# A change to a kernel

A Trainium2 kernel in raw Bass for eight cores. Each change is traced through the code before it is run; then its result is given, and at the end why.

## The inputs

From the reference program:

~~~python
D_MODEL = 1024
BATCH = 1
SEQ = 1024
DEPTH = 1
MIX_WIDTH = D_MODEL
ATTN_WIDTH = MIX_WIDTH // 2
POOL_WIDTH = MIX_WIDTH - ATTN_WIDTH
N_DIFF_HEADS = 4
DIFF_HEAD_DIM = ATTN_WIDTH // N_DIFF_HEADS // 2
DIFF_V_DIM = 2 * DIFF_HEAD_DIM
POOL_WINDOWS = (2, 4, 8, 16)
N_POOL_GROUPS = len(POOL_WINDOWS)
POOL_GROUP_DIM = POOL_WIDTH // N_POOL_GROUPS
IN_WIDTH = 3 * ATTN_WIDTH + POOL_WIDTH
FF_MULTIPLE = 256
D_FF = ((8 * D_MODEL + 3 * FF_MULTIPLE - 1) // (3 * FF_MULTIPLE)) * FF_MULTIPLE
Q_BLOCK = 128
NORM_EPS = 1e-5
kernel_name = "hymba_diffattn_multiscale_pool_block"
_drawn_inputs = setup_inputs
def setup_inputs(seed: int = 0) -> dict:
    key = jax.random.key(seed)
    ks = jax.random.split(key, 14)
    f32 = jnp.float32
    def nrm(k, shape, fan_in):
        return jax.random.normal(k, shape, f32) * (fan_in ** -0.5)
    def gain(k, shape):
        return 1.0 + 0.02 * jax.random.normal(k, shape, f32)
    return {
        "x": jax.random.normal(ks[0], (BATCH, SEQ, D_MODEL), f32),
        "norm1_g": gain(ks[1], (DEPTH, D_MODEL)),
        "w_in": nrm(ks[2], (DEPTH, D_MODEL, IN_WIDTH), D_MODEL),
        "lam_qk": 0.1 * jax.random.normal(ks[3], (DEPTH, 4, DIFF_HEAD_DIM), f32),
        "subln_g": gain(ks[4], (DEPTH, DIFF_V_DIM)),
        "pool_w": nrm(ks[5], (DEPTH, N_POOL_GROUPS, POOL_GROUP_DIM, POOL_GROUP_DIM), POOL_GROUP_DIM),
        "pool_scale": gain(ks[6], (DEPTH, POOL_WIDTH)),
        "w_out": nrm(ks[7], (DEPTH, MIX_WIDTH, D_MODEL), MIX_WIDTH),
        "norm2_g": gain(ks[8], (DEPTH, D_MODEL)),
        "w_gate": nrm(ks[9], (DEPTH, D_MODEL, D_FF), D_MODEL),
        "w_up": nrm(ks[10], (DEPTH, D_MODEL, D_FF), D_MODEL),
        "w_down": nrm(ks[11], (DEPTH, D_FF, D_MODEL), D_FF),
        "final_g": gain(ks[12], (D_MODEL,)),
    }
def setup_inputs(seed=0):
    import zlib
    import numpy as np
    out = dict(_drawn_inputs(seed))
    spreads = {}
    factors = {'lam_qk': 8.0, 'subln_g': 5.884, 'pool_scale': 5.288, 'norm2_g': 5.004, 'final_g': 2.894}
    for name, (base, spread) in spreads.items():
        noise = np.random.default_rng([zlib.crc32(name.encode()), seed]).standard_normal(out[name].shape)
        drawn = base * np.exp(spread * noise) if base else spread * noise
        out[name] = __import__('jax').numpy.asarray(drawn.astype(out[name].dtype))
    for name, factor in factors.items():
        out[name] = (out[name] * factor).astype(out[name].dtype)
    return out
~~~

## The kernel

This version passes the check below. Parts that the changes do not touch are left out, as marked.

~~~python
import math
from contextlib import ExitStack
import numpy as np
import concourse.bass as bass
from concourse import mybir
F32 = mybir.dt.float32
F32R = mybir.dt.float32r
ALU = mybir.AluOpType
ACT = mybir.ActivationFunctionType
CORES = 8
P = 128
BANK = 512
KIB = 1024
SEQ = D = 1024
HD = 64
H = G = 4
FF = 2816
NT = SEQ // P
KD = D // P
HALF = SEQ // 2
ATTN = H * P
POOL_WINDOWS = (2, 4, 8, 16)
NORM_EPS = 1e-5
LAMBDA_INIT = 0.8 - 0.6 * math.exp(-0.3 * 0)
SCALE = HD ** -0.5
MASKED = -1.0e30
HIGHEST = 3.0e38
DMA_SCRATCH = 1024
RUNS = 4
RUN = P // RUNS
STRETCH = SEQ // RUNS
HALO = max(POOL_WINDOWS)
SEEN = HALO + RUN
OWN = RUNS * SEEN
OTILE = OWN // 2
SPLIT = 6
FC = 256
NCH = FF // FC
FB = FC // P
GU_SLOTS, DN_SLOTS, DN_HIGH = 5, 4, 3
def hybrid_block(nc, x_all, x_first, x_cols, x_own, x_res, w_q, w_k012, w_k3, w_v, w_u, w_out, w_gu, w_dn, g1_col, g2, gf, lam,
                 subln_col, pool_w, pscale_col, q_pos, inv_count, out):
    with ExitStack() as ctx:
        def sem(name):
            return ctx.enter_context(nc.semaphore(name))
        def at(name, offset, shape, dt=F32):
            return nc.alloc_sbuf_tensor_at(name, [P, *shape], dt, offset=offset)
        RA = 2 * KIB
        RB = RA + 64 * KIB
        RC = RB + 64 * KIB
        RD = RC + 32 * KIB
        RE = RD + 28 * KIB
        RF = RE + 16 * KIB
# ... lines 54 to 89 left out
        x2 = at("x2", RD + 24 * KIB, [D])
# ... lines 91 to 96 left out
        h2n = at("h2n", RE, [D])
        h2T_hi = at("h2T_hi", RE + 4 * KIB, [KD, P], F32R)
        h2T_lo = at("h2T_lo", RE + 8 * KIB, [KD, P], F32R)
        y_out = at("y_out", RE + 12 * KIB, [D])
        mask = at("mask", RF, [SEQ])
        g2_row = at("g2_row", RF, [D])
        gf_row = at("gf_row", RF, [D])
        rs_row = at("rs_row", RF + 4 * KIB, [SEQ])
        counts = at("counts", RF + 4 * KIB, [P])
# ... lines 106 to 110 left out
        ident = at("ident", RF + 14 * KIB, [P])
        small = [RF + 14 * KIB + 512]
        def tiny(name, n):
            offset, small[0] = small[0], small[0] + 32 * -(-n // 8)
            return at(name, offset, [n])
        g1c, pscale, sub_gain = tiny("g1c", KD), tiny("pscale", G), tiny("sub_gain", 2)
        qpos, mhalf = tiny("qpos", 2), tiny("mhalf", NT)
        lam_sum, lam_exp, neg_lam = tiny("lam_sum", 2), tiny("lam_exp", 2), tiny("neg_lam", 2)
        ones, rs_o = tiny("ones", 2), tiny("rs_o", OWN)
# ... lines 120 to 124 left out
        ss_2, ms_2, rs_2 = tiny("ss_2", 2), tiny("ms_2", 2), tiny("rs_2", 2)
        ss_3, ms_3, rs_3 = tiny("ss_3", 3), tiny("ms_3", 3), tiny("rs_3", 2)
        gu_at = [RC, RB, RB + 16 * KIB, RA, RA + 16 * KIB]
        dn_at = [RB + 56 * KIB, RB + 48 * KIB, RA + 32 * KIB, RA + 40 * KIB]
        gu_hi_at = [RB + 32 * KIB, RD]
        dn_hi_at = [RD + 16 * KIB, RA + 48 * KIB, RA + 56 * KIB]
        gu_raw = [at(f"gu_raw{i}", o, [KD, 2 * FC]) for i, o in enumerate(gu_at)]
# ... lines 132 to 136 left out
        PS = ctx.enter_context(nc.psum_tensor("PS", [P, 8, BANK], F32))
        def bank(b):
            return PS[:, b, :]
        K_BANK = {(0, 0): 0, (0, 1): 1, (1, 0): 2, (1, 1): 3, (2, 0): 4, (2, 1): 5, (3, 0): 4, (3, 1): 5}
        SX_BANK, SO_BANK, RS_BANK, S_BANK, T_BANK = 7, 6, 7, 0, 6
        Q_BANK = (7, 6, 7, 6)
        U_BANK = (4, 5, 0, 2)
        Y_BANK, AT_BANK, A_BANK, H2_BANK, GU_BANK, FT_BANK = 7, 6, 2, 6, 2, 4
        WARM_BANK = 7
        def sum_col(t, n=1):
            return bank(SX_BANK)[:, t:t + n] if t < 4 else bank(SO_BANK)[:, 2 + t:2 + t + n]
        def k_done(h, half):
            return 2 * h + half + 1
        WK_PARTS = (slice(0, 1), slice(1, 2), slice(2, 4), slice(4, 6), slice(6, 8))
        WK_PART_OF = (0, 1, 2, 2, 3, 3, 4, 4)
        WK3 = len(WK_PARTS)
        WO_PARTS = (slice(4, 6), slice(0, 2), slice(2, 4), slice(6, 8))
        WO_AFTER = {0: (0,), 2: (1, 2), 4: (3,), 6: ()}
        OUT_PARTS = (slice(0, 640), slice(640, D))
        LAST_PARTS = (slice(0, HALF), slice(HALF, HALF + 256), slice(HALF + 256, D))
        LAST_BANKS = (0, 6, 7)
        def last_product(i):
            return bank(LAST_BANKS[i])[:, 0:LAST_PARTS[i].stop - LAST_PARTS[i].start]
        def runs(ap):
            return ap.rearrange("p (r n) -> p r n", r=RUNS)
        def u_cols(g):
            return slice(HALO - POOL_WINDOWS[g], SEEN)
# ... lines 164 to 171 left out
        x2_here, g2_here, gf_here = sem("x2_here"), sem("g2_here"), sem("gf_here")
# ... lines 173 to 186 left out
        s_mm, s_read, exp_done, att_ready = sem("s_mm"), sem("s_read"), sem("exp_done"), sem("att_ready")
# ... lines 188 to 190 left out
        sq_a, sq_a_v, ms_a_ready, pow_a, an_ready, at_mm, at_hi, at_lo = (
            sem("sq_a"), sem("sq_a_v"), sem("ms_a_ready"), sem("pow_a"), sem("an_ready"), sem("at_mm"), sem("at_hi"), sem("at_lo"))
        wo_hi, wo_lo, o_mm = sem("wo_hi"), sem("wo_lo"), sem("o_mm")
        x2_ready, sq_2, pow_2, h2_ready = sem("x2_ready"), sem("sq_2"), sem("pow_2"), sem("h2_ready")
        h2_mm, h2_hi, h2_lo = sem("h2_mm"), sem("h2_hi"), sem("h2_lo")
        gu_hi, gu_lo, dn_hi, dn_lo = sem("gu_hi"), sem("gu_lo"), sem("dn_hi"), sem("dn_lo")
        gu_mm, silu_done, gated_ready, ft_mm, act_hi_ready, act_lo_ready = (
            sem("gu_mm"), sem("silu_done"), sem("gated_ready"), sem("ft_mm"), sem("act_hi_ready"), sem("act_lo_ready"))
        d_mm, right_sum, y_sum, y_gain, sq_3, pow_3, out_done = (
            sem("d_mm"), sem("right_sum"), sem("y_sum"), sem("y_gain"), sem("sq_3"), sem("pow_3"), sem("out_done"))
        y_ready = [sem(f"y_ready{i}") for i in range(2)]
        def halves(i):
            return slice(i * HALF, (i + 1) * HALF)
        def block_cols(i):
            return slice(i * P, (i + 1) * P)
        def xt_part(n):
            return (0, halves(n)) if n < 2 else (n - 1, slice(0, SEQ))
        block = ctx.enter_context(nc.Block())
        @block.sync
        def _(sp):
            def load_xt(n):
                k, cols = xt_part(n)
                sp.dma_start(xT_raw[:, k, cols], x_first[n] if k == 0 else x_cols[k - 1]).then_inc(xt_here[n], 16)
            def load_wk(i):
                ks = WK_PARTS[i]
                sp.dma_start(wk_raw[:, ks, :], w_k012[ks].rearrange("k p n -> p k n")).then_inc(wk_here[i], 16)
            def load_x(t):
                sp.dma_start(xn[:, :, t, :], x_all[t * P:(t + 1) * P, :].rearrange("p (i n) -> p i n", i=2)).then_inc(x_here[t], 16)
            def load_wq(h):
                sp.dma_start(wq[:, h, :, :], w_q[h]).then_inc(wq_here[h], 16)
# ... lines 221 to 226 left out
            for i in range(2, 5):
                load_wk(i)
                load_xt(2 * i - 1)
                load_xt(2 * i)
            sp.dma_start(xo[:, :, :], x_own).then_inc(xo_here, 16)
            load_wq(0)
            sp.dma_start(qpos[:, 0:1], q_pos).then_inc(qpos_here, 16)
            load_wq(1)
            sp.dma_start(lam_in[:, :, :], lam).then_inc(consts_here, 16)
            sp.dma_start(sub_gain[:, 1:2], subln_col).then_inc(consts_here, 16)
            sp.dma_start(wk3_raw[:, :, :], w_k3).then_inc(wk_here[WK3], 16)
            for t in range(4):
                load_x(t)
# ... lines 240 to 242 left out
                load_x(t)
            sp.dma_start(inv_cnt[:, :, :], inv_count).then_inc(inv_here, 16)
            sp.dma_start(pscale[:, :], pscale_col).then_inc(pool_here, 16)
            sp.dma_start(pw[:, :, :], pool_w).then_inc(pool_here, 16)
            for g in range(G):
                sp.wait_ge(q_mm, g + 1)
                sp.dma_start(wu[g][:, :, :], w_u[g]).then_inc(wu_here[g], 16)
            sp.wait_ge(k_mm, 2 * H)
            for t in range(SPLIT, NT):
                load_x(t)
            def load_wo(i):
                sp.dma_start(wo_raw[:, WO_PARTS[i], :], w_out[WO_PARTS[i].start // 2]).then_inc(wo_here[i], 16)
            def load_wv(i):
                ks = slice(2 * i, 2 * i + 2)
                sp.wait_ge(u_mm, i + 1)
                sp.dma_start(wv[:, ks, :], w_v[i]).then_inc(wv_here[i], 16)
            load_wo(0)
            for i in range(4):
# ... lines 261 to 263 left out
            load_wo(3)
            def load_gu(c):
                if c >= GU_SLOTS:
                    sp.wait_ge(gu_mm, c - GU_SLOTS + 1)
                for i in range(2):
                    ks = slice(4 * i, 4 * i + 4)
                    sp.dma_start(gu_raw[c % GU_SLOTS][:, ks, :], w_gu[c, i]).then_inc(gu_here[c % GU_SLOTS][i], 16)
            def load_dn(c):
                if c >= DN_SLOTS:
                    sp.wait_ge(d_mm, c - DN_SLOTS + 1)
                sp.dma_start(dn_raw[c % DN_SLOTS][:, :, :], w_dn[c]).then_inc(dn_here[c % DN_SLOTS], 16)
            sp.wait_ge(s_read, 2 * H)
            sp.dma_start(g2_row[:, :], g2).then_inc(g2_here, 16)
            sp.wait_ge(t_mm, 2 * H)
            load_gu(0)
            sp.wait_ge(y_mm, 1)
            load_dn(0)
            sp.wait_ge(z_mm, KD // 2)
            load_gu(1)
            sp.wait_ge(z_mm, KD)
            sp.dma_start(x2[:, :], x_res).then_inc(x2_here, 16)
            load_gu(2)
            load_dn(1)
            sp.wait_ge(o_mm, 2)
            for c in range(2, NCH):
                if c + 1 < NCH:
                    load_gu(c + 1)
                load_dn(c)
                if c == 2:
                    sp.wait_ge(h2_ready, 2)
                    sp.dma_start(gf_row[:, :], gf).then_inc(gf_here, 16)
            sp.wait_ge(y_ready[0], 1)
            sp.dma_start(out[:, OUT_PARTS[0]], y_out[:, OUT_PARTS[0]]).then_inc(out_done, 16)
            sp.wait_ge(out_done, 32)
        @block.gpsimd
        def _(gp):
            chain = [0]
            def link(ins):
                chain[0] += 1
                ins.then_inc(poolc, 1)
                gp.wait_ge(poolc, chain[0])
            nc.gpsimd.iota(counts[:, :], pattern=[[37, P]], base=1, channel_multiplier=61,
                           allow_small_or_imprecise_dtypes=True).then_inc(counts_set, 1)
            link(nc.gpsimd.memset(ident[:, :], 0.0))
            nc.gpsimd.affine_select(out=ident[:, :], in_=ident[:, :], compare_op=ALU.not_equal, fill=1.0,
                                    base=0, pattern=[[-1, P]], channel_multiplier=1).then_inc(ident_set, 1)
            nc.gpsimd.memset(ones[:, :], 1.0).then_inc(ones_set, 1)
            nc.gpsimd.iota(kpos[:, :], pattern=[[1, SEQ]], base=0, channel_multiplier=0,
                           allow_small_or_imprecise_dtypes=True).then_inc(kpos_set, 1)
            nc.gpsimd.memset(mhalf[:, :], -0.5).then_inc(mhalf_set, 1)
            gp.wait_ge(mhalf_set, 1)
            def root_x(i):
                ts = slice(4 * i, 4 * i + 4)
                gp.wait_ge(ms_x_ready, i + 1)
                nc.gpsimd.tensor_tensor(rs_x[:, ts], ms_x[:, ts], mhalf[:, 0:4], ALU.pow).then_inc(pow_x, 1)
            root_x(0)
            root_x(1)
            gp.wait_ge(ms_o_ready, 1)
            nc.gpsimd.tensor_tensor(rs_c[0:OTILE, :], ms_o[0:OTILE, :], mhalf[0:OTILE, 0:2], ALU.pow).then_inc(pow_o, 1)
            gp.wait_ge(ms_a_ready, 1)
            nc.gpsimd.tensor_tensor(sc_a[:, :], ms_a[:, :], mhalf[:, 0:H], ALU.pow).then_inc(pow_a, 1)
            def root_parts(parts, ready, ss, ms, rs, done):
                gp.wait_ge(ready, 1)
                link(nc.gpsimd.tensor_scalar(ms[:, 0:1], ss[:, 0:1], NORM_EPS, None, ALU.add))
                for i in range(1, parts):
                    gp.wait_ge(ready, i + 1)
                    link(nc.gpsimd.tensor_tensor(ms[:, i:i + 1], ms[:, i - 1:i], ss[:, i:i + 1], ALU.add))
                nc.gpsimd.tensor_tensor(rs[:, 0:1], ms[:, parts - 1:parts], mhalf[:, 0:1], ALU.pow).then_inc(done, 1)
            root_parts(2, sq_2, ss_2, ms_2, rs_2, pow_2)
            root_parts(len(LAST_PARTS), sq_3, ss_3, ms_3, rs_3, pow_3)
        @block.scalar
        def _(act):
            nc.scalar.preload_act_table_set("natural_log_exp_and_others")
            def high_wk(i):
                ks = WK_PARTS[i]
                act.wait_ge(wk_here[i], 16)
                nc.scalar.copy(wk_high[:, ks, :], wk_raw[:, ks, :]).then_inc(wk_hi, 1)
            def high_wk3():
                act.wait_ge(wk_here[WK3], 16)
                nc.scalar.copy(wk3_high[:, :, :], wk3_raw[:, :, :]).then_inc(wk_hi, 1)
            def high_xt(n):
                k, cols = xt_part(n)
                act.wait_ge(xt_here[n], 16)
                nc.scalar.activation(xT_hi[:, k, cols], xT_raw[:, k, cols], ACT.Copy, scale=g1c[:, k:k + 1]).then_inc(xt_hi, 1)
            def square_xt(k):
                nc.scalar.activation(sq[k][:, :], xT_raw[:, k, :], ACT.Square).then_inc(sq_x, 1)
            def high_h(t):
                act.wait_ge(x_here[t], 16)
                act.wait_ge(pow_x, t // 4 + 1)
                nc.scalar.activation(xn_hi[:, :, t, :], xn[:, :, t, :], ACT.Copy, scale=rs_x[:, t:t + 1]).then_inc(hn_hi, 1)
            def late_h(t):
                act.wait_ge(x_here[t], 16)
                act.wait_ge(pow_x, t // 4 + 1)
                nc.scalar.activation(xn[:, :, t, :], xn[:, :, t, :], ACT.Copy, scale=rs_x[:, t:t + 1]).then_inc(hn_late, 1)
            def copy_rs(i):
                act.wait_ge(rs_mm, i + 1)
                nc.scalar.copy(rs_row[:, halves(i)], bank(RS_BANK)).then_inc(rs_row_ready, 1)
            def copy_rs_own():
                act.wait_ge(ro_mm, 1)
                nc.scalar.copy(rs_o[:, :], bank(SO_BANK)[:, 0:OWN]).then_inc(rs_o_ready, 1)
            def exps(h):
                for r in range(2):
                    i = 2 * h + r
                    act.wait_ge(s_read, i + 1)
                    nc.scalar.activation(prob[:, h % 2, r, :], prob[:, h % 2, r, :], ACT.Exp, bias=nbias[:, i:i + 1],
                                         scale=-1.0, accum_out=lsum[:, i:i + 1]).then_inc(exp_done, 1)
# ... lines 370 to 379 left out
            def high_y():
                act.wait_ge(y_mm, 1)
                act.wait_ge(pool_here, 32)
                for g in range(G):
                    nc.scalar.activation(mix_hi[:, H + g, :], bank(Y_BANK)[:, block_cols(g)], ACT.Copy,
                                         scale=pscale[:, g:g + 1]).then_inc(y_hi, 1)
# ... lines 386 to 434 left out
            def high_wo(i):
                act.wait_ge(wo_here[i], 16)
                if i == 3:
                    act.wait_ge(y_mm, 1)
                nc.scalar.copy(wo_high[:, WO_PARTS[i], :], wo_raw[:, WO_PARTS[i], :]).then_inc(wo_hi, 1)
            def high_gu(c, i):
                ks = slice(4 * i, 4 * i + 4)
                act.wait_ge(gu_here[c % GU_SLOTS][i], 16 * (c // GU_SLOTS + 1))
                if c < 2:
                    act.wait_ge(z_mm, KD // 2 if (c, i) == (0, 0) else KD)
                else:
                    act.wait_ge(gu_mm, c - 1)
                nc.scalar.copy(gu_high[c % 2][:, ks, :], gu_raw[c % GU_SLOTS][:, ks, :]).then_inc(gu_hi, 1)
# ... lines 448 to 457 left out
            def high_dn(c):
                act.wait_ge(dn_here[c % DN_SLOTS], 16 * (c // DN_SLOTS + 1))
                if c == 0:
                    act.wait_ge(z_mm, KD)
                elif c < DN_HIGH:
                    act.wait_ge(o_mm, 2)
                else:
                    act.wait_ge(d_mm, c - DN_HIGH + 1)
                nc.scalar.copy(dn_high[c % DN_HIGH][:, :, :], dn_raw[c % DN_SLOTS][:, :, :]).then_inc(dn_hi, 1)
            high_gu(0, 1)
            act.wait_ge(a_mm, 1)
            for h in range(2):
                nc.scalar.activation(a_n[:, h, :], bank(A_BANK + h)[:, 0:P], ACT.Square,
                                     accum_out=ss_a[:, h:h + 1]).then_inc(sq_a, 1)
            high_gu(1, 0)
            act.wait_ge(at_mm, 1)
            nc.scalar.activation(mix_hi[:, 0:H, :], bank(AT_BANK).rearrange("p (h c) -> p h c", c=P), ACT.Copy,
                                 scale=sub_gain[:, 0:1]).then_inc(at_hi, 1)
            high_gu(1, 1)
            def high_h2(i):
                act.wait_ge(h2_mm, i + 1)
                nc.scalar.copy(h2T_hi[:, 4 * i:4 * i + 4, :],
                               bank(H2_BANK + i).rearrange("p (n c) -> p n c", c=P)).then_inc(h2_hi, 1)
            def square_x2(i):
                act.wait_ge(x2_ready, i + 1)
                nc.scalar.activation(y_out[:, halves(i)], x2[:, halves(i)], ACT.Square, scale=D ** -0.5,
                                     accum_out=ss_2[:, i:i + 1]).then_inc(sq_2, 1)
            high_h2(0)
            square_x2(0)
            square_x2(1)
            high_h2(1)
            high_dn(0)
            act.wait_ge(pow_2, 1)
            def silu(c):
                act.wait_ge(gu_mm, c + 1)
                if c >= 2:
                    act.wait_ge(gated_ready, c - 1)
                nc.scalar.activation(silu_g[:, c % 2, :], bank(GU_BANK + c % 2)[:, 0:FC], ACT.Silu,
                                     scale=rs_2[:, 0:1]).then_inc(silu_done, 1)
            def high_act(c):
                act.wait_ge(ft_mm, c + 1)
                if c >= 2:
                    act.wait_ge(d_mm, c - 1)
                nc.scalar.copy(act_hi[:, c % 2, :], bank(FT_BANK + c % 2)[:, 0:FC]).then_inc(act_hi_ready, 1)
            for c in range(NCH):
                silu(c)
# ... lines 504 to 508 left out
                if c + 1 < NCH:
                    high_dn(c + 1)
            high_act(NCH - 1)
            for i, cols in enumerate(LAST_PARTS):
                act.wait_ge(y_sum, i + 1)
                nc.scalar.activation(h2n[:, cols], x2[:, cols], ACT.Square, scale=D ** -0.5,
                                     accum_out=ss_3[:, i:i + 1]).then_inc(sq_3, 1)
            act.wait_ge(pow_3, 1)
            act.wait_ge(y_gain, len(LAST_PARTS))
            nc.scalar.activation(y_out[:, OUT_PARTS[1]], y_out[:, OUT_PARTS[1]], ACT.Copy, scale=rs_3[:, 0:1]).then_inc(y_ready[1], 1)
            act.wait_ge(y_ready[1], 1)
            nc.scalar.dma_start(out[:, OUT_PARTS[1]], y_out[:, OUT_PARTS[1]]).then_inc(out_done, 16)
        @block.vector
        def _(ve):
            chain = [0]
            def link(ins):
                chain[0] += 1
                ins.then_inc(dvec, 1)
                ve.wait_ge(dvec, chain[0])
            def low_wk(i):
                ks = WK_PARTS[i]
                ve.wait_ge(wk_hi, i + 1)
                nc.vector.tensor_tensor(wk_low[:, ks, :], wk_raw[:, ks, :], wk_high[:, ks, :].bitcast(F32),
                                        ALU.subtract).then_inc(wk_lo, 1)
            def low_wk3():
                ve.wait_ge(wk_hi, WK3 + 1)
                nc.vector.tensor_tensor(wk3_low[:, :, :], wk3_raw[:, :, :], wk3_high[:, :, :].bitcast(F32),
                                        ALU.subtract).then_inc(wk_lo, 1)
# ... lines 537 to 544 left out
            def low_h(t):
                ve.wait_ge(hn_hi, t + 1)
                nc.vector.scalar_tensor_tensor(out=xn_lo[:, :, t, :], in0=xn[:, :, t, :], scalar=rs_x[:, t:t + 1],
                                               in1=xn_hi[:, :, t, :].bitcast(F32), op0=ALU.mult,
                                               op1=ALU.subtract).then_inc(hn_lo, 1)
            def add_squares(k):
                ve.wait_ge(sq_x, k + 1)
                if k > 1:
                    ve.wait_ge(sum_x, k - 1)
                nc.vector.tensor_tensor(sq[0][:, :], sq[0][:, :], sq[k][:, :], ALU.add).then_inc(sum_x, 1)
            def scaled_kt(h, half):
                ve.wait_ge(k_mm, k_done(h, 1 if h == 2 else half))
                ve.wait_ge(rs_row_ready, half + 1)
                nc.vector.tensor_tensor(kT[h, half][:, :], bank(K_BANK[h, half]), rs_row[:, halves(half)],
                                        ALU.mult).then_inc(kt_ready, 1)
            def scaled_q(first, last):
                ve.wait_ge(q_mm, last + 1)
                ve.wait_ge(rs_o_ready, 1)
                for h in range(first, last + 1):
                    nc.vector.tensor_tensor(runs(qT[:, h, :]), runs(bank(Q_BANK[h])[:, block_cols(h)]),
                                            runs(rs_o[:, :])[:, :, HALO:SEEN], ALU.mult).then_inc(qt_ready, 1)
            def scaled_u(g):
                ve.wait_ge(u_mm, g + 1)
                b, i = divmod(g, 2)
                seen = u_cols(g)
                nc.vector.tensor_tensor(runs(uT[b][:, i, :])[:, :, seen], runs(bank(U_BANK[g])[:, 0:OWN])[:, :, seen],
                                        runs(rs_o[:, :])[:, :, seen], ALU.mult).then_inc(u_ready, 1)
# ... lines 572 to 607 left out
            def low_t(h):
                for b in range(2):
                    n = min(SPLIT - 4 * b, 4)
                    ve.wait_ge(t_hi, 3 * h + (3 if b else 1))
                    blocks = bank(T_BANK + b).rearrange("p (n c) -> p n c", c=P)[:, 0:n, :]
                    nc.vector.tensor_tensor(attT_lo[:, 4 * b:4 * b + n, h, :], blocks,
                                            attT_hi[:, 4 * b:4 * b + n, h, :].bitcast(F32), ALU.subtract).then_inc(t_lo, 1)
# ... lines 615 to 641 left out
            def mean_squares(i):
                ve.wait_ge(sx_mm, i + 1)
                if i == 1:
                    ve.wait_ge(so_mm, 1)
                nc.vector.tensor_scalar(ms_x[:, 4 * i:4 * i + 4], sum_col(4 * i, 4), 1.0 / D, NORM_EPS, ALU.mult,
                                        ALU.add).then_inc(ms_x_ready, 1)
# ... lines 648 to 704 left out
            def low_wo(i):
                ve.wait_ge(wo_hi, i + 1)
                nc.vector.tensor_tensor(wo_low[:, WO_PARTS[i], :], wo_raw[:, WO_PARTS[i], :],
                                        wo_high[:, WO_PARTS[i], :].bitcast(F32), ALU.subtract).then_inc(wo_lo, 1)
            def low_gu(c, i):
                ks = slice(4 * i, 4 * i + 4)
                ve.wait_ge(gu_hi, 2 * c + i + 1)
                nc.vector.tensor_tensor(gu_low[c % GU_SLOTS][:, ks, :], gu_raw[c % GU_SLOTS][:, ks, :],
                                        gu_high[c % 2][:, ks, :].bitcast(F32), ALU.subtract).then_inc(gu_lo, 1)
            def low_y():
                ve.wait_ge(y_hi, G)
                for g in range(G):
                    nc.vector.scalar_tensor_tensor(out=mix_lo[:, H + g, :], in0=bank(Y_BANK)[:, block_cols(g)],
                                                   scalar=pscale[:, g:g + 1], in1=mix_hi[:, H + g, :].bitcast(F32),
                                                   op0=ALU.mult, op1=ALU.subtract).then_inc(y_lo, 1)
# ... lines 720 to 741 left out
            nc.vector.scalar_tensor_tensor(out=ms_a[:, :], in0=ss_a[:, :], scalar=1.0 / P, in1=eps_l[:, :], op0=ALU.mult,
                                           op1=ALU.add).then_inc(ms_a_ready, 1)
            ve.wait_ge(pow_a, 1)
            for h in range(H):
                nc.vector.tensor_scalar(a_n[:, h, :], bank(A_BANK + h)[:, 0:P] if h < 2 else a_n[:, h, :], sc_a[:, h:h + 1], None,
                                        ALU.mult).then_inc(an_ready, 1)
            low_gu(0, 1)
            ve.wait_ge(at_hi, 1)
            nc.vector.scalar_tensor_tensor(out=mix_lo[:, 0:H, :], in0=bank(AT_BANK).rearrange("p (h c) -> p h c", c=P),
                                           scalar=sub_gain[:, 0:1], in1=mix_hi[:, 0:H, :].bitcast(F32), op0=ALU.mult,
                                           op1=ALU.subtract).then_inc(at_lo, 1)
            ve.wait_ge(x2_here, 16)
            ve.wait_ge(g2_here, 16)
            def residual(i):
                ve.wait_ge(o_mm, i + 1)
                nc.vector.tensor_tensor(x2[:, halves(i)], bank(i), x2[:, halves(i)], ALU.add).then_inc(x2_ready, 1)
                ve.wait_ge(x2_ready, i + 1)
                nc.vector.tensor_tensor(h2n[:, halves(i)], x2[:, halves(i)], g2_row[:, halves(i)], ALU.mult).then_inc(h2_ready, 1)
            def low_h2(i):
                ve.wait_ge(h2_hi, i + 1)
                nc.vector.tensor_tensor(h2T_lo[:, 4 * i:4 * i + 4, :], bank(H2_BANK + i).rearrange("p (n c) -> p n c", c=P),
                                        h2T_hi[:, 4 * i:4 * i + 4, :].bitcast(F32), ALU.subtract).then_inc(h2_lo, 1)
            low_gu(1, 0)
            residual(0)
            residual(1)
            for i in range(2):
                low_h2(i)
            low_gu(1, 1)
            def low_dn(c):
                ve.wait_ge(dn_hi, c + 1)
                nc.vector.tensor_tensor(dn_low[c % DN_SLOTS][:, :, :], dn_raw[c % DN_SLOTS][:, :, :],
                                        dn_high[c % DN_HIGH][:, :, :].bitcast(F32), ALU.subtract).then_inc(dn_lo, 1)
            low_dn(0)
            ve.wait_ge(pow_2, 1)
            def low_act(c):
                ve.wait_ge(act_hi_ready, c + 1)
                nc.vector.tensor_tensor(act_lo[:, c % 2, :], bank(FT_BANK + c % 2)[:, 0:FC], act_hi[:, c % 2, :].bitcast(F32),
                                        ALU.subtract).then_inc(act_lo_ready, 1)
            for c in range(NCH):
                ve.wait_ge(silu_done, c + 1)
# ... lines 782 to 793 left out
            low_act(NCH - 1)
            ve.wait_ge(gf_here, 16)
            def last_sum(i):
                ve.wait_ge(d_mm, NCH + i)
                if i == 1:
                    ve.wait_ge(right_sum, 1)
                cols = LAST_PARTS[i]
                nc.vector.tensor_tensor(x2[:, cols], last_product(i), x2[:, cols], ALU.add).then_inc(y_sum, 1)
            def last_gain(i):
                ve.wait_ge(y_sum, i + 1)
                cols = LAST_PARTS[i]
                nc.vector.tensor_tensor(y_out[:, cols], x2[:, cols], gf_row[:, cols], ALU.mult).then_inc(y_gain, 1)
            ve.wait_ge(d_mm, NCH - 1)
            nc.vector.tensor_tensor(x2[:, halves(1)], bank(1), x2[:, halves(1)], ALU.add).then_inc(right_sum, 1)
            last_sum(0)
            last_sum(1)
            last_sum(2)
            last_gain(0)
            last_gain(1)
            last_gain(2)
            ve.wait_ge(y_gain, 2)
            ve.wait_ge(pow_3, 1)
            nc.vector.tensor_scalar(y_out[:, OUT_PARTS[0]], y_out[:, OUT_PARTS[0]], rs_3[:, 0:1], None, ALU.mult).then_inc(y_ready[0], 1)
        @block.tensor
        def _(pe):
            def three(dst, a_hi, a_lo, b_hi, b_lo, start, stop):
                nc.tensor.matmul(dst, a_hi, b_hi, start=start, stop=False)
                nc.tensor.matmul(dst, a_hi, b_lo, start=False, stop=False)
                return nc.tensor.matmul(dst, a_lo, b_hi, start=False, stop=stop)
            def two_halves(banks, a_hi, a_lo, b_hi, b_lo, start, stop):
                for a, b, first, last in ((a_hi, b_hi, start, (False, False)), (a_hi, b_lo, False, (False, False)),
                                         (a_lo, b_hi, False, stop)):
                    mm = [nc.tensor.matmul(bank(banks + i), a, b[:, halves(i)], start=first, stop=last[i]) for i in range(2)]
                return mm
            def keep_warm(n, b=WARM_BANK):
                for _ in range(n):
                    nc.tensor.matmul(bank(b)[:, 0:P], dense[:, :], dense[:, :], start=True, stop=True)
            def own_sums():
                pe.wait_ge(sum_o, 1)
                pe.wait_ge(ones_set, 1)
                for a in range(2):
                    mm = nc.tensor.matmul(bank(SO_BANK)[0:OTILE, a:a + 1], xo_sq[:, 0, a * OTILE:(a + 1) * OTILE], ones[:, 0:1],
                                          start=True, stop=True)
                mm.then_inc(so_mm, 1)
            def spread_own():
                pe.wait_ge(pow_o, 1)
                for a in range(2):
                    tr = nc.tensor.transpose(bank(SO_BANK)[:, a * OTILE:(a + 1) * OTILE], rs_c[0:OTILE, a:a + 1].to_broadcast([OTILE, P]),
                                             ident[0:OTILE, 0:OTILE])
                tr.then_inc(ro_mm, 1)
            six = [(h, half) for h in range(3) for half in range(2)]
            def first_step():
                for half in range(2):
                    pe.wait_ge(wk_hi, 1)
                    pe.wait_ge(xt_hi, half + 1)
                    for h in range(3):
                        nc.tensor.matmul(bank(K_BANK[h, half]), wk_high[:, 0, block_cols(h)], xT_hi[:, 0, halves(half)],
                                         start=True, stop=False)
                pe.wait_ge(wk_lo, 1)
                for h, half in six:
                    nc.tensor.matmul(bank(K_BANK[h, half]), wk_low[:, 0, block_cols(h)], xT_hi[:, 0, halves(half)],
                                     start=False, stop=False)
                pe.wait_ge(xt_lo, 2)
                for h, half in six:
                    nc.tensor.matmul(bank(K_BANK[h, half]), wk_high[:, 0, block_cols(h)], xT_lo[0][:, halves(half)],
                                     start=False, stop=False)
            def high_step(k):
                pe.wait_ge(wk_lo, WK_PART_OF[k] + 1)
                pe.wait_ge(xt_hi, k + 2)
                for h, half in six:
                    nc.tensor.matmul(bank(K_BANK[h, half]), wk_high[:, k, block_cols(h)], xT_hi[:, k, halves(half)],
                                     start=False, stop=False)
                    nc.tensor.matmul(bank(K_BANK[h, half]), wk_low[:, k, block_cols(h)], xT_hi[:, k, halves(half)],
                                     start=False, stop=False)
            def low_step(k):
                pe.wait_ge(xt_lo, k + 2)
                for h, half in six:
                    mm = nc.tensor.matmul(bank(K_BANK[h, half]), wk_high[:, k, block_cols(h)], xT_lo[k][:, halves(half)],
                                          start=False, stop=k == KD - 1)
                    if k == KD - 1:
                        mm.then_inc(k_mm, 1)
            def row_sums(i):
                pe.wait_ge(sum_x, KD - 1)
                pe.wait_ge(ones_set, 1)
                for t in range(4 * i, 4 * i + 4):
                    mm = nc.tensor.matmul(sum_col(t), sq[0][:, block_cols(t)], ones[:, 0:1], start=True, stop=True)
                mm.then_inc(sx_mm, 1)
# ... lines 881 to 932 left out
            def pool_in(g, first=0, last=KD):
                seen = u_cols(g)
                pe.wait_ge(wu_here[g], 16)
                if g >= 2:
                    pe.wait_ge(s_read, 2 * H)
                dst = runs(bank(U_BANK[g])[:, 0:OWN])[:, :, seen]
                for k in range(first, last):
# ... lines 940 to 943 left out
            def pool_out():
                pe.wait_ge(res_ready, G)
                pe.wait_ge(pool_here, 32)
                for g in range(G):
                    mm = nc.tensor.matmul(bank(Y_BANK)[:, block_cols(g)], pw[:, g, :], resid[:, g, :], start=True, stop=True)
                mm.then_inc(y_mm, 1)
            pe.wait_ge(dense_set, 1)
            keep_warm(16)
            first_step()
            for k in range(1, KD - 2):
                high_step(k)
# ... lines 955 to 989 left out
            def z_copied(d):
                pe.wait_ge(z_odd if d % 2 else z_even, d // 2 + 1)
# ... lines 992 to 1032 left out
            def out_project(e, i, start, stop):
                return three(bank(i), mix_hi[:, e, :], mix_lo[:, e, :], wo_high[:, e, halves(i)], wo_low[:, e, halves(i)],
                             start, stop)
            def out_pool(e):
                for i in range(2):
                    out_project(e, i, e == H, False)
# ... lines 1039 to 1045 left out
            for h in range(H):
                tr = nc.tensor.transpose(bank(AT_BANK)[:, block_cols(h)], a_n[:, h, :], ident[:, :])
            tr.then_inc(at_mm, 1)
            out_pool(KD - 1)
            pe.wait_ge(at_hi, 1)
# ... lines 1051 to 1055 left out
                mm = nc.tensor.matmul(bank(0), mix_lo[:, e, :], wo_high[:, e, halves(0)], start=False, stop=e == H - 1)
            mm.then_inc(o_mm, 1)
            def transpose_h2(i):
                pe.wait_ge(h2_ready, i + 1)
                if i == 0:
                    pe.wait_ge(at_lo, 1)
                for k in range(4):
                    tr = nc.tensor.transpose(bank(H2_BANK + i)[:, block_cols(k)], h2n[:, block_cols(4 * i + k)], ident[:, :])
                tr.then_inc(h2_mm, 1)
            def gate_up(c):
                if c >= 2:
                    pe.wait_ge(gated_ready, c - 1)
                for k in range(KD):
                    if k % 4 == 0:
                        pe.wait_ge(gu_lo, 2 * c + k // 4 + 1)
                    mm = three(bank(GU_BANK + c % 2), h2T_hi[:, k, :], h2T_lo[:, k, :], gu_high[c % 2][:, k, :],
                               gu_low[c % GU_SLOTS][:, k, :], k == 0, k == KD - 1)
                mm.then_inc(gu_mm, 1)
            def first_gate_up():
                dst = bank(GU_BANK)
                for i in range(2):
                    ks = range(4 * i, 4 * i + 4)
                    pe.wait_ge(h2_hi, i + 1)
                    pe.wait_ge(gu_lo, i + 1)
                    for k in ks:
                        nc.tensor.matmul(dst, h2T_hi[:, k, :], gu_high[0][:, k, :], start=k == 0, stop=False)
                        nc.tensor.matmul(dst, h2T_hi[:, k, :], gu_low[0][:, k, :], start=False, stop=False)
                    if i == 0:
                        transpose_h2(1)
                    pe.wait_ge(h2_lo, i + 1)
                    for k in ks:
                        mm = nc.tensor.matmul(dst, h2T_lo[:, k, :], gu_high[0][:, k, :], start=False, stop=k == KD - 1)
                mm.then_inc(gu_mm, 1)
            def transpose_act(c):
                pe.wait_ge(gated_ready, c + 1)
                if c >= 2:
                    pe.wait_ge(act_lo_ready, c - 1)
                for f in range(FB):
                    tr = nc.tensor.transpose(bank(FT_BANK + c % 2)[:, block_cols(f)], gated[:, c % 2, block_cols(f)], ident[:, :])
                tr.then_inc(ft_mm, 1)
            def down(c):
                pe.wait_ge(act_lo_ready, c + 1)
# ... lines 1098 to 1110 left out
                                       i > 0 and f == 0, f == FB - 1)
                        mm.then_inc(d_mm, 1)
            for e in range(H):
                if e == H - 1:
                    transpose_h2(0)
                mm = out_project(e, 1, False, e == H - 1)
            mm.then_inc(o_mm, 1)
# ... lines 1118 to 1126 left out
def kernel(x, norm1_g, w_in, lam_qk, subln_g, pool_w, pool_scale, w_out, norm2_g, w_gate, w_up, w_down, final_g):
    import concourse.bacc as bacc
    from concourse.bass_utils import run_bass_kernel_spmd
    def lay(a):
        return np.ascontiguousarray(np.asarray(a, dtype=np.float32))
    def by_rows(w):
        return lay(w.reshape(KD, P, -1).transpose(1, 0, 2))
    def by_block(w):
        return lay(w.reshape(KD, P, H, P).transpose(2, 1, 0, 3))
    def in_pieces(w, n):
        return lay(w.reshape(KD // n, n, P, -1).transpose(0, 2, 1, 3))
    def spread(a):
        return lay(np.broadcast_to(a, (P, *a.shape[1:])))
# ... lines 1140 to 1142 left out
    shared = {
# ... lines 1144 to 1152 left out
        "w_gu": lay(np.concatenate([gate, up], axis=4)),
        "w_dn": lay(lay(w_down)[0].reshape(NCH, FB, P, D).transpose(0, 2, 1, 3)),
        "g1_col": lay(lay(norm1_g).reshape(KD, P).T),
        "g2": spread(lay(norm2_g).reshape(1, D)),
        "gf": spread(lay(final_g).reshape(1, D)),
        "lam": spread(lay(lam_qk).reshape(1, 4, HD)),
        "subln_col": lay(subln_g).reshape(P, 1),
        "pool_w": lay(lay(pool_w)[0].transpose(1, 0, 2)),
        "pscale_col": lay(lay(pool_scale).reshape(G, P).T),
    }
    order = ["x_all", "x_first", "x_cols", "x_own", "x_res", "w_q", "w_k012", "w_k3", "w_v", "w_u", "w_out", "w_gu", "w_dn", "g1_col", "g2", "gf", "lam",
             "subln_col", "pool_w", "pscale_col", "q_pos", "inv_count"]
    halo_rows = np.concatenate([np.zeros((HALO, D), np.float32), rows])
    maps, places = [], []
# ... lines 1167 to 1179 left out
    args = [nc.dram_tensor(name, list(maps[0][name].shape), F32, kind="ExternalInput").ap() for name in order]
    out = nc.dram_tensor("out_rows", [P, D], F32, kind="ExternalOutput").ap()
# ... lines 1182 to 1188 left out
~~~

## The check

Each version is built for the chip and then run in the instruction-level simulator with its race detector on. The run must end, and the outputs must be finite and agree with the reference within bounds. A version can fail by a data race, a semaphore race, a deadlock, NaN or inf, wrong values, a read of memory that it has not written, or a refusal by the build. The simulator fills memory that was never written with NaN and refuses most reads of bytes that still belong to an earlier tile.

## Change 1, to the kernel above

~~~diff
--- before.py
+++ after.py
@@ -37,8 +37,8 @@
 FC = 256
 NCH = FF // FC
 FB = FC // P
-GU_SLOTS, DN_SLOTS, DN_HIGH = 5, 4, 3
-def hybrid_block(nc, x_all, x_first, x_cols, x_own, x_res, w_q, w_k012, w_k3, w_v, w_u, w_out, w_gu, w_dn, g1_col, g2, gf, lam,
+GU_SLOTS, DN_SLOTS, DN_HIGH = 5, 5, 3
+def hybrid_block(nc, x_all, x_first, x_cols, x_own, x_res, w_q, w_k012, w_k3, w_v, w_u, w_out, w_gu, w_dn, g1_col, g2_col, gf, lam,
                  subln_col, pool_w, pscale_col, q_pos, inv_count, out):
     with ExitStack() as ctx:
         def sem(name):
@@ -99,7 +99,6 @@
         h2T_lo = at("h2T_lo", RE + 8 * KIB, [KD, P], F32R)
         y_out = at("y_out", RE + 12 * KIB, [D])
         mask = at("mask", RF, [SEQ])
-        g2_row = at("g2_row", RF, [D])
         gf_row = at("gf_row", RF, [D])
         rs_row = at("rs_row", RF + 4 * KIB, [SEQ])
         counts = at("counts", RF + 4 * KIB, [P])
@@ -113,6 +112,7 @@
         def tiny(name, n):
             offset, small[0] = small[0], small[0] + 32 * -(-n // 8)
             return at(name, offset, [n])
+        g2c = tiny("g2c", KD)
         g1c, pscale, sub_gain = tiny("g1c", KD), tiny("pscale", G), tiny("sub_gain", 2)
         qpos, mhalf = tiny("qpos", 2), tiny("mhalf", NT)
         lam_sum, lam_exp, neg_lam = tiny("lam_sum", 2), tiny("lam_exp", 2), tiny("neg_lam", 2)
@@ -125,7 +125,7 @@
         ss_2, ms_2, rs_2 = tiny("ss_2", 2), tiny("ms_2", 2), tiny("rs_2", 2)
         ss_3, ms_3, rs_3 = tiny("ss_3", 3), tiny("ms_3", 3), tiny("rs_3", 2)
         gu_at = [RC, RB, RB + 16 * KIB, RA, RA + 16 * KIB]
-        dn_at = [RB + 56 * KIB, RB + 48 * KIB, RA + 32 * KIB, RA + 40 * KIB]
+        dn_at = [RB + 56 * KIB, RB + 48 * KIB, RC + 24 * KIB, RA + 32 * KIB, RA + 40 * KIB]
         gu_hi_at = [RB + 32 * KIB, RD]
         dn_hi_at = [RD + 16 * KIB, RA + 48 * KIB, RA + 56 * KIB]
         gu_raw = [at(f"gu_raw{i}", o, [KD, 2 * FC]) for i, o in enumerate(gu_at)]
@@ -191,13 +191,14 @@
         sq_a, sq_a_v, ms_a_ready, pow_a, an_ready, at_mm, at_hi, at_lo = (
             sem("sq_a"), sem("sq_a_v"), sem("ms_a_ready"), sem("pow_a"), sem("an_ready"), sem("at_mm"), sem("at_hi"), sem("at_lo"))
         wo_hi, wo_lo, o_mm = sem("wo_hi"), sem("wo_lo"), sem("o_mm")
-        x2_ready, sq_2, pow_2, h2_ready = sem("x2_ready"), sem("sq_2"), sem("pow_2"), sem("h2_ready")
+        x2_ready, sq_2, pow_2 = sem("x2_ready"), sem("sq_2"), sem("pow_2")
         h2_mm, h2_hi, h2_lo = sem("h2_mm"), sem("h2_hi"), sem("h2_lo")
         gu_hi, gu_lo, dn_hi, dn_lo = sem("gu_hi"), sem("gu_lo"), sem("dn_hi"), sem("dn_lo")
         gu_mm, silu_done, gated_ready, ft_mm, act_hi_ready, act_lo_ready = (
             sem("gu_mm"), sem("silu_done"), sem("gated_ready"), sem("ft_mm"), sem("act_hi_ready"), sem("act_lo_ready"))
         d_mm, right_sum, y_sum, y_gain, sq_3, pow_3, out_done = (
             sem("d_mm"), sem("right_sum"), sem("y_sum"), sem("y_gain"), sem("sq_3"), sem("pow_3"), sem("out_done"))
+        two_sums, sq_3v, three_sums = sem("two_sums"), sem("sq_3v"), sem("three_sums")
         y_ready = [sem(f"y_ready{i}") for i in range(2)]
         def halves(i):
             return slice(i * HALF, (i + 1) * HALF)
@@ -243,6 +244,7 @@
                 load_x(t)
             sp.dma_start(inv_cnt[:, :, :], inv_count).then_inc(inv_here, 16)
             sp.dma_start(pscale[:, :], pscale_col).then_inc(pool_here, 16)
+            sp.dma_start(g2c[:, :], g2_col).then_inc(g2_here, 16)
             sp.dma_start(pw[:, :, :], pool_w).then_inc(pool_here, 16)
             for g in range(G):
                 sp.wait_ge(q_mm, g + 1)
@@ -272,26 +274,24 @@
                 if c >= DN_SLOTS:
                     sp.wait_ge(d_mm, c - DN_SLOTS + 1)
                 sp.dma_start(dn_raw[c % DN_SLOTS][:, :, :], w_dn[c]).then_inc(dn_here[c % DN_SLOTS], 16)
-            sp.wait_ge(s_read, 2 * H)
-            sp.dma_start(g2_row[:, :], g2).then_inc(g2_here, 16)
             sp.wait_ge(t_mm, 2 * H)
             load_gu(0)
             sp.wait_ge(y_mm, 1)
             load_dn(0)
             sp.wait_ge(z_mm, KD // 2)
             load_gu(1)
+            sp.wait_ge(s_read, 2 * H)
+            sp.dma_start(gf_row[:, :], gf).then_inc(gf_here, 16)
             sp.wait_ge(z_mm, KD)
             sp.dma_start(x2[:, :], x_res).then_inc(x2_here, 16)
             load_gu(2)
             load_dn(1)
+            sp.wait_ge(at_mm, 1)
+            load_dn(2)
             sp.wait_ge(o_mm, 2)
-            for c in range(2, NCH):
-                if c + 1 < NCH:
-                    load_gu(c + 1)
+            for c in range(3, NCH):
+                load_gu(c)
                 load_dn(c)
-                if c == 2:
-                    sp.wait_ge(h2_ready, 2)
-                    sp.dma_start(gf_row[:, :], gf).then_inc(gf_here, 16)
             sp.wait_ge(y_ready[0], 1)
             sp.dma_start(out[:, OUT_PARTS[0]], y_out[:, OUT_PARTS[0]]).then_inc(out_done, 16)
             sp.wait_ge(out_done, 32)
@@ -330,7 +330,12 @@
                     link(nc.gpsimd.tensor_tensor(ms[:, i:i + 1], ms[:, i - 1:i], ss[:, i:i + 1], ALU.add))
                 nc.gpsimd.tensor_tensor(rs[:, 0:1], ms[:, parts - 1:parts], mhalf[:, 0:1], ALU.pow).then_inc(done, 1)
             root_parts(2, sq_2, ss_2, ms_2, rs_2, pow_2)
-            root_parts(len(LAST_PARTS), sq_3, ss_3, ms_3, rs_3, pow_3)
+            gp.wait_ge(sq_3, 1)
+            link(nc.gpsimd.tensor_scalar(ms_3[:, 0:1], ss_3[:, 0:1], NORM_EPS, None, ALU.add))
+            gp.wait_ge(sq_3, 2)
+            nc.gpsimd.tensor_tensor(ms_3[:, 1:2], ms_3[:, 0:1], ss_3[:, 1:2], ALU.add).then_inc(two_sums, 1)
+            gp.wait_ge(three_sums, 1)
+            nc.gpsimd.tensor_tensor(rs_3[:, 0:1], ms_3[:, 2:3], mhalf[:, 0:1], ALU.pow).then_inc(pow_3, 1)
         @block.scalar
         def _(act):
             nc.scalar.preload_act_table_set("natural_log_exp_and_others")
@@ -476,8 +481,11 @@
             high_gu(1, 1)
             def high_h2(i):
                 act.wait_ge(h2_mm, i + 1)
-                nc.scalar.copy(h2T_hi[:, 4 * i:4 * i + 4, :],
-                               bank(H2_BANK + i).rearrange("p (n c) -> p n c", c=P)).then_inc(h2_hi, 1)
+                act.wait_ge(g2_here, 16)
+                for j in range(4):
+                    k = 4 * i + j
+                    nc.scalar.activation(h2T_hi[:, k, :], bank(H2_BANK + i)[:, block_cols(j)], ACT.Copy,
+                                         scale=g2c[:, k:k + 1]).then_inc(h2_hi, 1)
             def square_x2(i):
                 act.wait_ge(x2_ready, i + 1)
                 nc.scalar.activation(y_out[:, halves(i)], x2[:, halves(i)], ACT.Square, scale=D ** -0.5,
@@ -509,7 +517,7 @@
                 if c + 1 < NCH:
                     high_dn(c + 1)
             high_act(NCH - 1)
-            for i, cols in enumerate(LAST_PARTS):
+            for i, cols in enumerate(LAST_PARTS[:2]):
                 act.wait_ge(y_sum, i + 1)
                 nc.scalar.activation(h2n[:, cols], x2[:, cols], ACT.Square, scale=D ** -0.5,
                                      accum_out=ss_3[:, i:i + 1]).then_inc(sq_3, 1)
@@ -751,20 +759,20 @@
                                            scalar=sub_gain[:, 0:1], in1=mix_hi[:, 0:H, :].bitcast(F32), op0=ALU.mult,
                                            op1=ALU.subtract).then_inc(at_lo, 1)
             ve.wait_ge(x2_here, 16)
-            ve.wait_ge(g2_here, 16)
             def residual(i):
                 ve.wait_ge(o_mm, i + 1)
                 nc.vector.tensor_tensor(x2[:, halves(i)], bank(i), x2[:, halves(i)], ALU.add).then_inc(x2_ready, 1)
-                ve.wait_ge(x2_ready, i + 1)
-                nc.vector.tensor_tensor(h2n[:, halves(i)], x2[:, halves(i)], g2_row[:, halves(i)], ALU.mult).then_inc(h2_ready, 1)
             def low_h2(i):
-                ve.wait_ge(h2_hi, i + 1)
-                nc.vector.tensor_tensor(h2T_lo[:, 4 * i:4 * i + 4, :], bank(H2_BANK + i).rearrange("p (n c) -> p n c", c=P),
-                                        h2T_hi[:, 4 * i:4 * i + 4, :].bitcast(F32), ALU.subtract).then_inc(h2_lo, 1)
+                ve.wait_ge(g2_here, 16)
+                ve.wait_ge(h2_hi, 4 * i + 4)
+                for j in range(4):
+                    k = 4 * i + j
+                    nc.vector.scalar_tensor_tensor(out=h2T_lo[:, k, :], in0=bank(H2_BANK + i)[:, block_cols(j)],
+                                                   scalar=g2c[:, k:k + 1], in1=h2T_hi[:, k, :].bitcast(F32), op0=ALU.mult,
+                                                   op1=ALU.subtract).then_inc(h2_lo, 1)
             low_gu(1, 0)
-            residual(0)
-            residual(1)
             for i in range(2):
+                residual(i)
                 low_h2(i)
             low_gu(1, 1)
             def low_dn(c):
@@ -806,10 +814,17 @@
             ve.wait_ge(d_mm, NCH - 1)
             nc.vector.tensor_tensor(x2[:, halves(1)], bank(1), x2[:, halves(1)], ALU.add).then_inc(right_sum, 1)
             last_sum(0)
+            last_gain(0)
             last_sum(1)
+            last_gain(1)
             last_sum(2)
-            last_gain(0)
-            last_gain(1)
+            cols = LAST_PARTS[2]
+            ve.wait_ge(y_sum, 3)
+            nc.vector.tensor_tensor_reduce(out=h2n[:, cols], in0=x2[:, cols], in1=x2[:, cols], scale=1.0 / D, scalar=0.0,
+                                           op0=ALU.mult, op1=ALU.add, accum_out=ss_3[:, 2:3]).then_inc(sq_3v, 1)
+            ve.wait_ge(sq_3v, 1)
+            ve.wait_ge(two_sums, 1)
+            nc.vector.tensor_tensor(ms_3[:, 2:3], ms_3[:, 1:2], ss_3[:, 2:3], ALU.add).then_inc(three_sums, 1)
             last_gain(2)
             ve.wait_ge(y_gain, 2)
             ve.wait_ge(pow_3, 1)
@@ -948,7 +963,7 @@
                     mm = nc.tensor.matmul(bank(Y_BANK)[:, block_cols(g)], pw[:, g, :], resid[:, g, :], start=True, stop=True)
                 mm.then_inc(y_mm, 1)
             pe.wait_ge(dense_set, 1)
-            keep_warm(16)
+            keep_warm(12)
             first_step()
             for k in range(1, KD - 2):
                 high_step(k)
@@ -1056,11 +1071,11 @@
                 mm = nc.tensor.matmul(bank(0), mix_lo[:, e, :], wo_high[:, e, halves(0)], start=False, stop=e == H - 1)
             mm.then_inc(o_mm, 1)
             def transpose_h2(i):
-                pe.wait_ge(h2_ready, i + 1)
+                pe.wait_ge(x2_ready, i + 1)
                 if i == 0:
                     pe.wait_ge(at_lo, 1)
                 for k in range(4):
-                    tr = nc.tensor.transpose(bank(H2_BANK + i)[:, block_cols(k)], h2n[:, block_cols(4 * i + k)], ident[:, :])
+                    tr = nc.tensor.transpose(bank(H2_BANK + i)[:, block_cols(k)], x2[:, block_cols(4 * i + k)], ident[:, :])
                 tr.then_inc(h2_mm, 1)
             def gate_up(c):
                 if c >= 2:
@@ -1075,15 +1090,15 @@
                 dst = bank(GU_BANK)
                 for i in range(2):
                     ks = range(4 * i, 4 * i + 4)
-                    pe.wait_ge(h2_hi, i + 1)
                     pe.wait_ge(gu_lo, i + 1)
                     for k in ks:
+                        pe.wait_ge(h2_hi, k + 1)
                         nc.tensor.matmul(dst, h2T_hi[:, k, :], gu_high[0][:, k, :], start=k == 0, stop=False)
                         nc.tensor.matmul(dst, h2T_hi[:, k, :], gu_low[0][:, k, :], start=False, stop=False)
                     if i == 0:
                         transpose_h2(1)
-                    pe.wait_ge(h2_lo, i + 1)
                     for k in ks:
+                        pe.wait_ge(h2_lo, k + 1)
                         mm = nc.tensor.matmul(dst, h2T_lo[:, k, :], gu_high[0][:, k, :], start=False, stop=k == KD - 1)
                 mm.then_inc(gu_mm, 1)
             def transpose_act(c):
@@ -1111,7 +1126,7 @@
                                        i > 0 and f == 0, f == FB - 1)
                         mm.then_inc(d_mm, 1)
             for e in range(H):
-                if e == H - 1:
+                if e == H - 2:
                     transpose_h2(0)
                 mm = out_project(e, 1, False, e == H - 1)
             mm.then_inc(o_mm, 1)
@@ -1153,14 +1168,14 @@
         "w_gu": lay(np.concatenate([gate, up], axis=4)),
         "w_dn": lay(lay(w_down)[0].reshape(NCH, FB, P, D).transpose(0, 2, 1, 3)),
         "g1_col": lay(lay(norm1_g).reshape(KD, P).T),
-        "g2": spread(lay(norm2_g).reshape(1, D)),
+        "g2_col": lay(lay(norm2_g).reshape(KD, P).T),
         "gf": spread(lay(final_g).reshape(1, D)),
         "lam": spread(lay(lam_qk).reshape(1, 4, HD)),
         "subln_col": lay(subln_g).reshape(P, 1),
         "pool_w": lay(lay(pool_w)[0].transpose(1, 0, 2)),
         "pscale_col": lay(lay(pool_scale).reshape(G, P).T),
     }
-    order = ["x_all", "x_first", "x_cols", "x_own", "x_res", "w_q", "w_k012", "w_k3", "w_v", "w_u", "w_out", "w_gu", "w_dn", "g1_col", "g2", "gf", "lam",
+    order = ["x_all", "x_first", "x_cols", "x_own", "x_res", "w_q", "w_k012", "w_k3", "w_v", "w_u", "w_out", "w_gu", "w_dn", "g1_col", "g2_col", "gf", "lam",
              "subln_col", "pool_w", "pscale_col", "q_pos", "inv_count"]
     halo_rows = np.concatenate([np.zeros((HALO, D), np.float32), rows])
     maps, places = [], []
~~~

### Trace

1. Hunks in order.
- Constants and signature: `DN_SLOTS` 4 to 5; `g2` becomes `g2_col`.
- Tiles: `g2_row` goes, `g2c` (8 columns) comes; `dn_at` gains `RC + 24 * KIB` as slot 2.
- Semaphores: `h2_ready` goes; `two_sums`, `sq_3v`, `three_sums` come.
- sync: `g2c` loaded early; `gf_row` after `s_read`; `load_dn(2)` after `at_mm`; the loop starts at 3.
- gpsimd: the last root is unrolled, with its third sum made elsewhere.
- scalar: `high_h2` is four scaled copies; two final squares remain.
- vector: `residual` without gain, `low_h2` in four pieces, interleaved; the third square moves here.
- tensor: warm-up 12; `transpose_h2` reads `x2`, half 0 now at `e == H - 2`; per-k waits.
- host: `g2_col` laid as [128, 8].

2. Do the `g2` names and bytes agree? The host lays `norm2_g` as `reshape(KD, P).T`, so column k holds gains of features 128k to 128k+127. After transposing block k of `x2`, partition p is feature 128k+p, which matches `g2c[:, k:k + 1]`. `order` and the signature both put `g2_col` between `g1_col` and `gf`. `g2_here` gets one increment of 16; ACT and DVE both wait for 16 before reading. Closed, with the argument passing itself in unprinted lines.

3. Space: RA=2, RB=66, RC=130, RD=162, RE=190, RF=206 KiB, so the tiny tiles start at 220.5 KiB, 3584 bytes below 224 KiB. Printed ones: g2c to mhalf 6×32, the three lam tiles 96, ones 32, rs_o 192×4=768, the ss/ms/rs tiles 192, in all 1280 bytes. Lines 120 to 124 are left out, so the total cannot be formed; the growth is 32 bytes. No failure is shown.

4. Slots. With five, dn slots run c=0..4, and c=5 reuses slot 0 after `d_mm >= 1`; c=10 reuses it after `d_mm >= 6`. `down(c-5)` has then read the slot, and its operands needed the ACT and DVE reads of the raw bytes. `high_dn` waits `16 * (c // 5 + 1)`: 16, 32 at c=5, 48 at c=10, matching one DMA per use. The build of `dn_raw`, `dn_low` and `dn_here` is left out.

5. New address: slot 2 holds RC+24 to RC+32 KiB; gu slot 0 holds RC to RC+16, so these do not overlap. Does something older still live there? The layout of RC is left out. The guard is `sp.wait_ge(at_mm, 1)`, after the transposes that read `a_n`, and PE runs in order to that point. Tensors read until `o_mm`, such as `mix_hi` and `mix_lo`, would break this if placed there; no printed line puts them there. Open, not a finding.

6. Slots 3 and 4 are RA+32 and RA+40, formerly slots 2 and 3; both loads still follow `o_mm >= 2`. `load_gu(3)` and `load_gu(4)` at RA also do.

7. Can sync starve the rest? It waits on `at_mm` after gu 0 to 2 and dn 0, 1 are issued. ACT before `at_mm` needs gu 0 and gu 1 only. Later, `load_gu(5)` waits `gu_mm >= 1`, `load_dn(5)` waits `d_mm >= 1`, needing only chunks already issued. At c=10 the waits are 6 and 6, with gu and dn up to 9 issued. No cycle.

8. `gf_row` overlies `mask` at RF. The wait `s_read >= 2 * H` is the one that released the same bytes to `g2_row`; the mask readers are among left-out lines. With `g2_row` gone nothing else printed sits there later. DVE still has `ve.wait_ge(gf_here, 16)` before the first `last_gain`.

9. The interleaving on DVE: `residual(0)` needs `o_mm >= 1`, incremented after the bank 0 group, before the final `for e in range(H)`. Then `low_h2(0)` needs `h2_hi >= 4`. That needs `h2_mm >= 1` from `transpose_h2(0)`, at e=2, waiting only `x2_ready >= 1` and `at_lo`. Is `o_mm` 2 needed first? No: PE then does e=2 and 3, increments `o_mm`, and DVE takes `residual(1)`. ACT's `square_x2(1)` waits `x2_ready >= 2`, then `high_h2(1)` waits `h2_mm >= 2`.

10. In `first_gate_up` the first half needs `gu_lo >= 1` and `h2_hi` 1..4; `transpose_h2(1)` needs `x2_ready >= 2`; then `h2_lo` 1..4 and, for k=4..7, 5..8. DVE reaches `h2_lo` 8 before `low_gu(1, 1)`; `gu_lo >= 2` came from `low_gu(0, 1)`. No cycle.

11. PSUM: `h2_mm` rises after all four transposes, DVE starts after all four ACT reads, so bank 6, then bank 7, has one engine at a time. Bank 6's old `AT_BANK` reads end with `at_lo`. Bank 1's open accumulation is untouched by a start in bank 6, since the Trainium skill's PSUM page confines that clear to the written bank. DVE reads bank 0 while PE fills bank 1. Bank 7's earlier `low_y` reads rest on waits left out; that transpose keeps its place.

12. Is `x2` overwritten under PE or ACT? Next write is `right_sum` after `d_mm >= NCH - 1`, past the transposes on PE; DVE passed `pow_2`, hence both `sq_2`. `h2T` half 0 is written earlier than before, from e=2 on; it lies within RE+4 to RE+12, and the operands being read have unprinted addresses.

13. The tail. DVE: `last_sum(0)`, `last_gain(0)`, and so on, with `y_sum` 1, 2, 3. ACT squares parts 0 and 1: `sq_3` = 2. GpSimd links `ms_3[:, 0:1]`, waits `sq_3 >= 2`, writes column 1, `two_sums`. DVE waits `sq_3v` and `two_sums`, adds into column 2, `three_sums`; GpSimd then takes the power. Every same-engine dependency has its wait, and no loop forms, since ACT waits for `pow_3` only after its two squares.

14. Values: ACT squares with scale D^-0.5; DVE uses 1/D on the product, the same mean. `h2n` columns 768 to 1023 are apart from ACT's. All operands of `tensor_tensor_reduce` are SBUF at partition 0, so VectorE can take them; the Trainium skill does not say how this call's arguments are named, and no printed line uses it. A build risk remains. `y_gain >= 2` covers 768 columns, enough for 640.

15. Legal operands: `low_h2` has one PSUM tensor, one SBUF tensor and a pointer scalar, within the one-PSUM-tensor rule of the Trainium skill's PSUM page. `high_h2` reads PSUM on ACT with a [128,1] scale. The old `h2_ready` waits are gone from all printed places.

16. Weighing: no printed fault remains. The riskiest access is the early `load_dn(2)` into RC+24, closed as far as printed by `sp.wait_ge(at_mm, 1)`; after it comes the new reduce call. A pass is forecast.

Verdict before the run: it passes the check (chance of passing: 83 in 100).

### Result

The version passed the check. It also gave the right result on a Trainium2 chip.

## Why change 1 passed

A near version failed with a data race:

~~~text
PsumBankConflict: PSUM bank conflict (core 0): DVE READ(PS) and the earlier Activation READ(PS) both use PSUM bank 6, partitions 0-31, and nothing orders them: the earlier instruction is Activation instruction #87 and engine DVE is only synchronized with Activation instructions through #84.
Prior Instruction I-502 : ACT Activation out=[dt.float32r@h2T_hi_117_set+384:[[1024, 128], [1, 128]]] in=[dt.float32@PS_set+3456:[[4096, 128], [1, 128]], 0, dt.float32@g2c_130_set+3:[[8, 128], [1, 1]], 0] func=ActivationFunctionType.Copy  update:S[h2_hi]++1
[cut]
~~~

From that version to this one:

~~~diff
--- before.py
+++ after.py
@@ -765,7 +765,7 @@
             def low_h2(i):
                 ve.wait_ge(g2_here, 16)
+                ve.wait_ge(h2_hi, 4 * i + 4)
                 for j in range(4):
                     k = 4 * i + j
-                    ve.wait_ge(h2_hi, k + 1)
                     nc.vector.scalar_tensor_tensor(out=h2T_lo[:, k, :], in0=bank(H2_BANK + i)[:, block_cols(j)],
                                                    scalar=g2c[:, k:k + 1], in1=h2T_hi[:, k, :].bitcast(F32), op0=ALU.mult,
~~~

The change turns one ScalarE copy per bank into four scaled copies, `bank(H2_BANK + i)[:, block_cols(j)]`, and has VectorE read the same four blocks. Bank 6 (then 7) is thus read by both engines, in pieces. The line that keeps them apart is `ve.wait_ge(h2_hi, 4 * i + 4)`: 4 for bank 6, 8 for bank 7, so VectorE starts only after all four ScalarE reads.

The near version had `ve.wait_ge(h2_hi, k + 1)` inside the loop instead. That orders each block's data but not the bank. The message names a VectorE read against Activation #87, whose output offset `+384` and PSUM offset 3456 = 6 × 512 + 384 make it k = 3, while VectorE was synchronized only through #84, likely k = 0. Its pair is therefore likely the j = 0 read after `h2_hi` 1.

The rule is from the message and from the Trainium skill's PSUM page: two engines may not access one bank and quadrant at once, reads against reads and disjoint columns included. The old kernel was protected by a single copy per bank and `ve.wait_ge(h2_hi, i + 1)`. The passing version gave the right result on a chip; the near version there is not run.

The trace in hindsight. The forecast was right. Step 11 decided it: "DVE starts after all four ACT reads, so bank 6, then bank 7, has one engine at a time". The `h2_hi` targets 4 and 8, the dn slot waits, the 1280 bytes and the 768 columns were recounted, and step 11 holds.

Steps 3, 5, 8 and 11 partly rested on left-out lines: the space total, the bytes at RC+24, the mask readers, and the earlier `low_y` reads of bank 7. Step 14 left the form of the `tensor_tensor_reduce` call open. The pass shows that the build accepts the call and the space, and that the detector found no race on these accesses in the simulated run.

To carry over. When one engine's PSUM read is split into pieces and a second engine reads the same pieces, check that the second waits for the last piece of the bank and quadrant, not just its own, or that the reads are ordered in another way: reads of disjoint columns of one bank and quadrant by two engines still conflict when nothing orders them.
